# A change to a kernel

A Trainium2 kernel in raw Bass. Each change is traced through the code before it is run; then its result is given, and at the end why.

## The inputs

From the reference program:

~~~python
D_MODEL = 1024
BATCH = 1
SEQ = 1024
DEPTH = 1
CHUNK = 64
HEAD_DIM = 64
N_BRANCH = 4
BRANCH_WIDTH = D_MODEL // N_BRANCH
CONV_WIDTH = 3
SC_WIDTH = BRANCH_WIDTH
SB_HEADS = BRANCH_WIDTH // HEAD_DIM
SB_WIDTH = SB_HEADS * HEAD_DIM
SB_BLOCK = 128
RW_HEADS = BRANCH_WIDTH // HEAD_DIM
RW_WIDTH = RW_HEADS * HEAD_DIM
RW_DECAY_LORA = 64
RW_A_LORA = 64
RW_GATE_LORA = 128
RW_GN_EPS = 64e-5
RW_DECAY_SCALE = math.exp(-0.5)
SG_GROUPS = 4
SG_WIDTH = BRANCH_WIDTH
SG_GROUP_WIDTH = SG_WIDTH // SG_GROUPS
SG_CHUNK = 128
D_FF = ((8 * D_MODEL // 3 + 127) // 128) * 128
RMS_EPS = 1e-6
LN_EPS = 1e-5
SC_OFF = 0
SB_OFF = SC_OFF + 3 * SC_WIDTH
RW_OFF = SB_OFF + 3 * SB_WIDTH
RW_COLS = 3 * RW_WIDTH + RW_DECAY_LORA + RW_A_LORA + RW_GATE_LORA
SG_OFF = RW_OFF + RW_COLS
GATE_OFF = SG_OFF + 2 * SG_WIDTH
IN_COLS = GATE_OFF + N_BRANCH * D_MODEL
D_MIX = D_MODEL
A_HEAD_DIM = 64
A_HEADS = (D_MIX // 2) // A_HEAD_DIM
A_WIDTH = A_HEADS * A_HEAD_DIM
BLOCK = 128
B_HEADS = 8
def setup_inputs(seed=0):
    out = dict(first_inputs(seed))
    for name, value in second_inputs(seed + 1).items():
        if name != "x":
            out[name + "_2"] = value
    return out
def setup_inputs(seed=0):
    import zlib
    import numpy as np
    out = dict(_drawn_inputs(seed))
    spreads = {}
    factors = {'gate_b': 3.707,
     'rw_w2': 4.082,
     'rw_a0': 7.69,
     'rw_k_k': 8.0,
     'rw_k_a': 6.841,
     'rw_gn_g': 7.526,
     'rw_gn_b': 8.0,
     'sg_ln_g': 8.0,
     'sg_ln_b': 8.0,
     'sg_b': 6.434,
     'ffn_norm_g': 2.807,
     'rel_bias_2': 8.0,
     'norm_gain_2': 6.438,
     'a_q_gain_2': 8.0,
     'a_k_gain_2': 8.0,
     'q_c_gain_2': 8.0,
     'kv_c_gain_2': 8.0,
     'qn_gain_2': 8.0,
     'qr_gain_2': 8.0,
     'kn_gain_2': 8.0,
     'kr_gain_2': 8.0}
    for name, (base, spread) in spreads.items():
        noise = np.random.default_rng([zlib.crc32(name.encode()), seed]).standard_normal(out[name].shape)
        drawn = base * np.exp(spread * noise) if base else spread * noise
        out[name] = jnp.asarray(drawn.astype(out[name].dtype))
    for name, factor in factors.items():
        out[name] = (out[name] * factor).astype(out[name].dtype)
    return out
~~~

## The kernel

This version passes the check below. Parts that the changes do not touch are left out, as marked.

~~~python
import math
from contextlib import ExitStack
import numpy as np
import concourse.bass as bass
from concourse import mybir
P = 128
T = 1024
D = 1024
KT = D // P
HALF = 512
NB = T // P
BW = 256
# ... lines 13 to 49 left out
T_BR = 56
# ... lines 51 to 60 left out
P_BR = 56
P_WO = P_BR + 32
# ... lines 63 to 76 left out
def outs_through(t):
    if t < T_BR:
        return t + 1
    if t < T_WO:
        return P_BR + MERGE_ORDER.index((t - T_BR, 3)) + 1
# ... lines 82 to 95 left out
    return P_OUT + (t - T_OUT + 1)
def ffn_block(t):
    n = t - T_FFN
    if n < 4:
        f, u = 0, (0, 3, 4, 5)[n]
    else:
        f, u = 1 + (n - 4) // 6, (n - 4) % 6
        if f == FT // 2:
            u += 1
    if u in (1, 2):
        return "down", 2 * (f - 1), u - 1
    j = 2 * f + (u > 3)
    return "up", P * j + (P * FT if u in (3, 5) else 0)
def block_dmas(t):
    if T_BR <= t < T_WO or t == T_IN2 + IN2_ORDER.index(19) or t == T_UQ:
        return 4
    return 2 if t in (T_UKV, T_UQ + 1) else 1
def loaded_value(t):
    return 16 * sum(block_dmas(s) for s in range(t % 2, t + 1, 2))
def block_columns(t):
    return 768 if T_UQ <= t < T_OUT else 1024
def frees_before(p):
    if p < P_RW:
        return min(p, P_GATE) // 2
    return P_GATE // 2 + (p - P_RW) // 2
EARLY = 1
# ... lines 122 to 128 stand in the diff
    "w_split", "prm_clear", "prm_in", "rel_in", "par_in", "h_ready", "x_out", "gate_ready",
    "y_split", "p_ready", "bias_rows", "bias_out", "at_s", "q_split", "kv_split", "pos_in",
    "at_pt_copied0", "at_pt_copied1", "out_taken", "consts", "wsg_copied", "wsg_ready", "masks", "rk_m", "rk_p", "rk_lv",
    "merge_add", "quads", "causal", "square", "square_used", "col_t", "cols", "x_t",
    "v_turned", "v_taken", "sg_normed", "sg_mixed", "sg_done", "sb_z", "sb_pt_copied",
    "sb_cut", "sb_pt", "sb_y_free", "sb_y", "sb_run",
    "rk_z", "rk_th", "rk_lora", "rk_sig", "rk_kk1", "rk_square", "rk_ss", "rk_max", "rk_rinv", "rk_cum",
    "rk_exp", "rk_bonus", "rk_bonus_p", "rk_vb", "rk_prep", "rk_xg", "rk_mats", "rk_mats_taken",
    "rk_m_p", "rk_x", "rk_x_added", "rk_tok_t", "rk_tok0", "rk_tok1", "rk_diag", "rk_post", "rk_post0",
    "rk_post1", "rk_chain", "rk_local", "rk_state", "rk_y", "rk_y_sb", "rk_yc", "rk_yc_sb", "rk_yc_sq", "rk_var",
    "rk_var_ln", "rk_rstd", "rk_g", "rk_y_done",
    "g_split", "h_split", "bias_p", "n2_sq", "n2_ss", "n2_q", "at_z", "at_o_taken", "at_o",
    "at_p", "at_pt", "at_root", "at_half_gated", "rot", "sines",
    "hn_sq", "hn_ss", "rot_used", "rope_mid", "hn_rt", "mix_high", "c_high", "tiles",
    "out_t", "w_high", "root", "high", "x_turned", "tok_root", "x_scaled", "sc_done", "sg_var", "sg_root",
    "sb_e", "sb_p", "c_first", "silu", "g_raw", "g_high", "angles", "x_normed", "p_free0", "p_free1",
    "x_acc", "scaled", "m_split", "conv_mid", "n2_rt", "mix_split", "w_loaded0", "w_loaded1", "x_in0", "x_in1",
    "gate_stored0", "gate_stored1", "gate_in0", "gate_in1", "gate_in2", "gate_in3", "x_back0",
    "x_back1", "table_in0", "table_in1", "table_in2", "stored0", "stored1", "pool_own", "act_own", "dve_own",
)
def hybrid_layers(nc, x, mix_norm_g, w_in, gate_b, sc_conv_w, sc_out, sb_out, rw_mu, rw_w0, rw_w2,
                  rw_a0, rw_a2, rw_g2, rw_k_k, rw_k_a, rw_r_k, rw_gn_g, rw_gn_b, rw_out, sg_ln_g,
                  sg_ln_b, sg_w, sg_b, sg_out, w_o, ffn_norm_g, w_up, ffn_conv_w, w_down,
                  final_norm_g, positions_2, rel_bias_2, norm_gain_2, w_in_2, a_q_gain_2,
                  a_k_gain_2, q_c_gain_2, w_uq_2, kv_c_gain_2, w_ukv_2, qn_gain_2, qr_gain_2,
                  kn_gain_2, kr_gain_2, w_out_2, bucket_table, rope_freq, out):
# ... lines 155 to 157 left out
    with ExitStack() as ctx:
        base = [-(-nc.sbuf_base // 32) * 32]
        def at(name, shape, dtype, offset):
            return nc.alloc_sbuf_tensor_at(name, shape, dtype, offset=offset)
# ... lines 162 to 191 left out
        X0 = base[0]
        x_t = at("x_t", [P, KT, T], F32, X0)
        W0 = X0 + 32768
# ... lines 195 to 197 left out
        H0 = W0 + 24576
        h_hi = at("h_hi", [P, KT, T], FR, H0)
        h_lo = at("h_lo", [P, KT, T], FR, H0 + 32768)
        A0 = H0 + 65536
        K = 1024
# ... lines 203 to 217 left out
        zr = at("zr", [P, 8, T], F32, X0)
# ... lines 219 to 226 left out
        sb_sig = at("sb_sig", [P, 2, 2, T], F32, X0)
        sb_keep = at("sb_keep", [P, 2, T], F32, X0 + 16 * K)
        sb_run = at("sb_run", [P, 2, T], F32, X0 + 24 * K)
# ... lines 230 to 238 left out
        tok = [NB, P]
        blocks = [2, NB, C]
        a_tok = [at(f"a_tok{ft}", [P] + tok, F32, H0 + o * K) for ft, o in enumerate((0, 52))]
        b_tok = [at(f"b_tok{ft}", [P] + tok, F32, H0 + o * K) for ft, o in enumerate((4, 56))]
        k_tok = [at(f"k_tok{ft}", [P] + tok, F32, H0 + o * K) for ft, o in enumerate((8, 60))]
        v_tok = [at(f"v_tok{ft}", [P] + tok, F32, o) for ft, o in enumerate((H0 + 12 * K, A0 + 28 * K))]
        m_t = at("m_t", [P] + blocks, F32, H0 + 16 * K)
        inv = at("inv", [P] + blocks, F32, H0 + 20 * K)
        m_lv = [at(f"m_lv{z}", [P] + blocks, F32, H0 + (24 + 4 * z) * K) for z in range(2)]
        m_p = at("m_p", [P] + blocks, F32, H0 + 32 * K)
        inv_t = [at(f"inv_t{ft}", [P] + blocks, F32, o) for ft, o in enumerate((H0 + 36 * K, A0 + 16 * K))]
        n_t = [at(f"n_t{ft}", [P] + blocks, F32, o) for ft, o in enumerate((H0 + 40 * K, A0 + 20 * K))]
        rk_t = [at(f"rk_t{ft}", [P] + blocks, F32, o) for ft, o in enumerate((H0 + 44 * K, X0 + 16 * K))]
        rb_t = [at(f"rb_t{ft}", [P] + blocks, F32, o) for ft, o in enumerate((H0 + 48 * K, A0 + 32 * K))]
        nv = [at(f"nv{ft}", [P] + blocks, F32, A0 + o * K) for ft, o in enumerate((36, 52))]
        xa = [at(f"xa{ft}", [P] + blocks, F32, A0 + o * K) for ft, o in enumerate((48, 64))]
        xnv = [at(f"xnv{ft}", [P] + blocks, F32, X0 + o * K) for ft, o in enumerate((8, 12))]
        s_step = [at(f"s_step{ft}", [P, 2, NB, C], F32, A0 + o * K) for ft, o in enumerate((56, 60))]
        s_all = at("s_all", [P, NCH, 2, C], F32, H0 + 24 * K)
        y_sb = [zr[:, ft, :] for ft in range(2)]
        yc = [zr[:, 2 + ft, :] for ft in range(2)]
        yc_sq = [zr[:, 4 + ft, :] for ft in range(2)]
        y_rstd = [at(f"y_rstd{ft}", [P, T], F32, H0 + (28, 44)[ft] * K) for ft in range(2)]
        y_hi = [at(f"y_hi{j}", [P, T], FR, H0 + o * K) for j, o in enumerate((0, 36, 16, 20, 4, 8, 28, 44))]
        y_lo = [at(f"y_lo{j}", [P, T], FR, o * K + (A0 if j < 4 else H0))
                for j, o in enumerate((0, 4, 8, 12, 12, 24, 48, 56))]
# ... lines 265 to 270 stand in the diff
        m_lo = at("m_lo", [P, KT, T], FR, A0 + 32 * K)
        x_back = at("x_back", [P, 2, T], F32, H0 + 56 * K)
        x_mid = at("x_mid", [P, KT, T], F32, A0)
        hid = at("hid", [P, 4, T], F32, A0 + 32 * K)
        g_hi = at("g_hi", [P, 2, T], FR, X0)
        g_lo = at("g_lo", [P, 2, T], FR, X0 + 8 * K)
        q_2 = at("q_2", [P, 4, T], F32, X0)
        k_2 = at("k_2", [P, 4, T], F32, X0 + 16 * K)
        v_2 = at("v_2", [P, NB, 512], F32, A0)
        z_a = at("z_a", [P, 4, T], F32, A0 + 16 * K)
        vt_2 = at("vt_2", [P, 4, T], F32, A0 + 32 * K)
        z_b = at("z_b", [P, 4, T], F32, A0 + 32 * K)
        c_q = at("c_q", [P, 2, T], F32, A0 + 48 * K)
        c_kv = at("c_kv", [P, T], F32, A0 + 56 * K)
        k_rope = at("k_rope", [P, T], F32, A0 + 60 * K)
        nsq = at("nsq", [P, T], F32, A0 + 64 * K)
        nrt = at("nrt", [P, T], F32, A0 + 44 * K)
        sum_0 = ones_row
        sum_1 = at("sum_1", [P, T], F32, A0 + 44 * K)
        in_scale = ones_row
        fin_gain = small[:, 72:80]
        fin_weight = small[:, 88:96]
        mid_sq = at("mid_sq", [P, T], F32, A0 + 64 * K)
        end_sq = at("end_sq", [P, 4, T], F32, X0 + 16 * K)
        pos_i = at("pos_i", [P, T], I32, A0 + 32 * K)
        ang = at("ang", [P, T], F32, A0 + 36 * K)
        turns = at("turns", [P, T], F32, A0 + 40 * K)
        table_0 = w_raw
        table = at("table", [P, 2, 2, T], F32, H0 + 48 * K)
        buckets = at("buckets", [33, 1152], F32, A0 + 56 * K)
        bias_vec = at("bias_vec", [HEADS_A, 1152], F32, A0 + 48 * K)
        att_s = at("att_s", [P, 4, 2, T], F32, H0)
        att_pt = at("att_pt", [P, 2, 2 * NB, P], F32, H0 + 32 * K)
        cq_hi = at("cq_hi", [P, 2, T], FR, H0 + 20 * K)
        cq_lo = at("cq_lo", [P, 2, T], FR, H0 + 28 * K)
        ckv_hi = at("ckv_hi", [P, 1, T], FR, A0 + 64 * K)
        ckv_lo = at("ckv_lo", [P, 1, T], FR, A0 + 56 * K)
        hsq = at("hsq", [P, 2, T], F32, H0)
        hrt = at("hrt", [P, 2, T], F32, H0 + 8 * K)
        rope_tmp = at("rope_tmp", [P, T], F32, H0 + 16 * K)
        k_tmp = at("k_tmp", [P, T], F32, A0 + 64 * K)
        q_rope = at("q_rope", [P, 2, T], F32, H0 + 36 * K)
        k_tile = at("k_tile", [P, 4, 2, T], F32, X0)
        q_tile = [at(f"q_tile{j}", [P, 2, T], F32, o + 8 * K * (j % 2))
                  for j, o in enumerate((H0 + 48 * K, H0 + 48 * K, A0 + 48 * K, A0 + 48 * K))]
        v_b = at("v_b", [P, NB, 512], F32, A0)
        causal = ones_row
        mix_hi = at("mix_hi", [P, KT, T], FR, X0)
        mix_lo = at("mix_lo", [P, KT, T], FR, A0 + 16 * K)
        x_back2 = at("x_back2", [P, 2, T], F32, H0)
        x_out = at("x_out", [P, 2, T], F32, H0 + 8 * K)
        out_tok = at("out_tok", [P, 2, NB, P], F32, H0 + 16 * K)
# ... lines 323 to 334 left out
        def weight_dmas(t):
# ... lines 336 to 338 left out
            if t < T_BR:
                n = IN_ORDER[t] if t < T_GATE else 24 + t - T_GATE if t < T_RW else 12 + RW_ORDER[t - T_RW]
                return [(raw_block(z, 8), tile(w_in[0], P * n))]
            if t < T_WO:
                return [(w_raw[:, z, 256 * n:256 * n + 256].rearrange("p (k c) -> p k c", k=2),
                         tile(w[0], P * (t - T_BR)))
# ... lines 345 to 368 left out
                if t == T_UQ:
                    return ([(place(k, 0, 256, 32), heads(k, 0, 8, C, DQK)) for k in range(2)]
                            + [(place(k, 256, 384, C), heads(k, 0, 2, 0, C)) for k in range(2)])
                return [(place(k, 0, 384, C), heads(k, 2, 6, 0, C)) for k in range(2)]
            return [(raw_block(z, 8), tile(w_out_2[0], P * (t - T_OUT)))]
        class Waits:
            def __init__(self, eng, own):
                self.eng, self.own, self.seen = eng, own, {}
            def __call__(self, name, n=1):
                self.seen[name] = self.seen.get(name, 0) + n
                self.eng.wait_ge(s[name], self.seen[name])
            def after(self, ins):
                ins.then_inc(s[self.own], 1)
                self(self.own)
        def x_square(e, k):
            if e == 0:
                return (cos_t if k % 2 else mid_sq)[:, :]
            return end_sq[:, k % 4, :]
        def x_total(e):
            return (sum_0, sum_1, sum_2)[e][:, :]
        def x_scale(e):
            return (up_scale, in_scale, fin_scale)[e][:, :]
        def slot(p):
            if P_FFN <= p < P_IN2 and p % 4 >= 2:
                return sm[:, 2 * (p % 2):2 * (p % 2) + 2, :].rearrange("p a b -> p (a b)")
            if P_BR <= p < P_BR + EARLY:
# ... lines 395 to 400 stand in the diff
            return sm[:, ch % 2, :].rearrange("p (f u c) -> p f u c", f=2, u=4)[:, :, u, :]
        def slot_frees(p):
            return frees_before(p - 2 if P_FFN + 2 <= p < P_IN2 else p)
        def bank(b):
            if b < 4:
                return sm[:, b, :]
            return gp[:, (b - 4) // 2, HALF * (b % 2):HALF * (b % 2) + HALF]
        PAIRS = 2 * NB
        def sb_chunks(m):
            before = sum(n // 4 + 1 for n in range(m))
            return [(c, before + c) for c in range(m // 4 + 1)]
        def sb_blocks(m, c):
            return [2 * k + hh for k in range(2 * c, min(2 * c + 2, m // 2 + 1)) for hh in range(2)]
        def sb_pieces(step):
            starts = [(m, step - SB_START[m]) for m in range(PAIRS)]
            turns = [(m, step - SB_START[m + 1]) for m in range(PAIRS)]
            return ([(m, c - 1) for m, c in turns if 1 <= c <= m // 4 + 1],
                    [(m, c) for m, c in turns if 0 <= c <= m // 4],
                    [(m, c) for m, c in starts if 0 <= c <= m // 8])
        def sb_scores_through(m, c):
            return sum(2 * (n // 8 + 1) for n in range(m)) + 2 * (c + 1)
        def at_unit(u):
            return u // 8 % 4, BLOCK_ORDER[u % 8]
        def at_chunks(u):
            before = sum(BLOCK_ORDER[n] // 2 + 1 for n in range(u % 8))
            first = PAIR_CHUNKS * (u // 8) + before
# ... lines 427 to 438 left out
        def at_small(kind, u, hh=None):
            c = 96 + 8 * kind + 2 * (u % 4)
            return small[:, c:c + 2] if hh is None else small[:, c + hh:c + hh + 1]
        @block.sync
        def _(sp):
# ... lines 444 to 475 left out
            sp.dma_start(buckets[:, :], bucket_table).then_inc(s["rel_in"], 16)
            sp.dma_start(freq[:, :], rope_freq).then_inc(s["par_in"], 16)
            taps = ffn_conv_w[0].rearrange("w (t p) -> (w t) p", p=P)
            sp.dma_start(prm[:, 1, :], taps[0:P]).then_inc(s["prm_in"], 16)
            sp.dma_start(prm[0:4, 2, :], taps[P:P + 4]).then_inc(s["prm_in"], 16)
            for n, a in enumerate((sg_ln_g[0], sg_ln_b[0])):
                sp.dma_start(row_g[:, n, :], a.partition_broadcast(P)).then_inc(s["par_in"], 16)
            sp.dma_start(lora[0:64, 0, :], rw_w2[0]).then_inc(s["par_in"], 16)
            sp.dma_start(lora[64:128, 0, :], rw_a2[0]).then_inc(s["par_in"], 16)
            sp.dma_start(lora[:, 1, :], rw_g2[0]).then_inc(s["par_in"], 16)
            sp.dma_start(sg_bias[:, :], sg_b[0]).then_inc(s["par_in"], 16)
            sp.dma_start(sg_w_raw[:, :, :], sg_w[0].rearrange("g t s -> t g s")).then_inc(s["par_in"], 16)
            load_weights(1)
            wait("x_turned", 2 * NB)
            sp.dma_start(x_spill, x_t[:, :, :]).then_inc(s["x_out"], 16)
            for t in range(2, T_GATE + 2):
                load_weights(t)
                if t == 4:
                    wait("bias_rows")
                    sp.dma_start(bias_spill, bias_vec[:, :]).then_inc(s["bias_out"], 16)
            for g in range(32):
                load_weights(T_GATE + 2 + g)
                sp.wait_ge(s["gate_ready"], g + 1)
                sp.dma_start(gates_spill[g], gate_out[:, g % 2, :]).then_inc(s[f"gate_stored{g % 2}"], 16)
            for t in range(T_RW + 2, T_BR + 2):
# ... lines 501 to 509 stand in the diff
            sp.wait_ge(s["rk_post"], 3)
            load_gate(0, 0)
            load_gate(0, 1)
# ... lines 513 to 529 stand in the diff
                if d >= 2:
                    p = P_WO + d - 2
                    sp.wait_ge(s[f"p_free{p % 2}"], frees_before(p) + 1)
                sp.dma_start(x_back[:, d % 2, :], x_spill[:, d, :]).then_inc(s[f"x_back{d % 2}"], 16)
                load_weights(T_WO + 2 + d)
            load_weights(T_FFN + 2)
            load_weights(T_FFN + 3)
            with sp.Fori(0, FT // 2 - 1) as i:
                for u in range(6):
                    sp.wait_ge(s["w_split"], 6 * i + (T_FFN + 3 + u))
                    kind, a, *half = ffn_block(T_FFN + 4 + u)
                    if kind == "up":
                        dst, src = raw_block(u % 2, 8), w_up[0][:, bass.ds(2 * P * i + a, P)]
                    else:
                        c = HALF * half[0]
                        dst, src = raw_block(u % 2, 2), w_down[0][bass.ds(2 * P * i + P * a, 2 * P), c:c + HALF]
                    sp.dma_start(dst, src.rearrange("(k p) c -> p k c", p=P)).then_inc(s[f"w_loaded{u % 2}"], 16)
            for t in range(T_IN2 - 2, T_IN2 + 2):
                load_weights(t)
            for t in range(T_IN2 + 2, T_UKV):
                load_weights(t)
                if t == T_IN2 + 12:
                    sp.wait_ge(s["x_normed"], KT)
                    sp.dma_start(x_spill, x_mid[:, :, :]).then_inc(s["x_out"], 16)
                if t == T_IN2 + 3:
                    sp.dma_start(pos_i[:, :], positions_2[0].partition_broadcast(P)).then_inc(s["pos_in"], 16)
# ... lines 556 to 573 left out
            for d in range(KT):
# ... lines 575 to 578 left out
                if d >= 2:
                    p = P_OUT + d - 2
                    sp.wait_ge(s[f"p_free{p % 2}"], frees_before(p) + 1)
# ... lines 582 to 594 left out
        def _(pool):
# ... lines 596 to 612 left out
            def split_weights(t):
# ... lines 614 to 617 left out
                if T_BR < t <= T_WO:
# ... lines 619 to 626 left out
            def fold_mask(n):
                wait.after(pool.tensor_tensor(masks[:, n, :], mask_full[:, 0:C], mask_full[:, C:P], ALU.add))
# ... lines 629 to 650 left out
            pool.tensor_tensor(center, center, ident[:, :], ALU.add).then_inc(s["masks"], 1)
# ... lines 652 to 671 left out
            for t in range(T_RW + 1, T_BR + 1):
                split_weights(t)
            def split_branch(n, y):
                for ft in range(2):
# ... lines 676 to 679 left out
                    pool.tensor_tensor(y_lo[j][:, :], y[:, ft, :], y_hi[j][:, :].bitcast(F32), ALU.subtract) \
                        .then_inc(s["y_split"], 1)
# ... lines 682 to 685 left out
                    if z == 10:
                        pool.wait_ge(s["sc_done"], 1)
                        pool.wait_ge(s["rk_post"], 3)
                        split_branch(0, y_a)
                    if n == 2:
                        pool.wait_ge(s["rk_p"], 2 * (z - 1) - 1)
                    elif n > 2:
                        pool.wait_ge(s["rk_p"], 2 * (z - 2))
                    pool.tensor_tensor(m_lv[n % 2][:, :, :, :].rearrange("p h u c -> p (h u) c"),
                                       m_t[:, :, :, :].rearrange("p h u c -> p (h u) c"),
                                       masks[:, 3 + n, :].unsqueeze(1).to_broadcast([P, NCH, C]),
                                       ALU.mult).then_inc(s["rk_lv"], 1)
            rk_levels(0)
            pool.wait_ge(s["rk_tok_t"], 7)
            for ft in range(2):
                ends = small[:, 32 + 16 * ft:48 + 16 * ft].rearrange("p (u q) -> p q u", q=2)
                for q in range(2):
                    ins = pool.tensor_tensor(s_step[ft][:, q], masks[:, 0, :].unsqueeze(1).to_broadcast([P, NB, C]),
                                             ends[:, q].unsqueeze(2).to_broadcast([P, NB, C]), ALU.mult)
                ins.then_inc(s["rk_diag"], 1)
            rk_levels(1)
            pool.wait_ge(s["rk_lv"], 10)
            pool.wait_ge(s["sg_done"], 4)
            split_branch(1, y_d)
            split_weights(T_BR + 1)
            for q, (d, n) in enumerate(MERGE_ORDER):
# ... lines 712 to 730 stand in the diff
            quads = quad_ones[:, :].rearrange("p (b c) -> p b c", b=4)
            select(quads, [[-32, 4], [0, 32]], 0, 1)
            select(quads, [[32, 4], [0, 32]], 31, -1)
            wait.after(pool.memset(rope_turn[:, :], 0.0))
            turn = rope_turn[:, :].rearrange("p (b h c) -> p b h c", b=4, h=2)
            select(turn[:, :, 1, :], [[-32, 4], [-1, 16]], 0, 1, ALU.not_equal, 1.0)
            select(turn[:, :, 0, :], [[-32, 4], [-1, 16]], -16, 1, ALU.not_equal, -1.0)
            pool.drain().then_inc(s["quads"], 1)
            def accumulate(e, k):
                pool.wait_ge(s["square"], KT * e + k + 1)
                if k == 1:
                    pool.wait_ge(s["square_used"], e)
                else:
                    pool.wait_ge(s["x_acc"], 6 * e + k - 1)
                pool.tensor_tensor(x_total(e), x_square(e, 0) if k == 1 else x_total(e), x_square(e, k), ALU.add) \
                    .then_inc(s["x_acc"], 1)
            for d in range(KT):
                split_weights(T_WO + 2 + d)
                if 1 <= d < KT - 1:
                    accumulate(0, d)
            for t in range(T_FFN + 2, T_IN2 + 1):
                split_weights(t)
            for k in range(1, 4):
                accumulate(1, k)
            split_weights(T_IN2 + 1)
            pool.wait_ge(s["h_split"], 4 * KT)
# ... lines 757 to 803 left out
        def _(pe):
# ... lines 805 to 962 left out
            for z in range(2):
                pe.wait_ge(s[f"p_free{z}"], frees_before(P_GATE))
# ... lines 965 to 1030 left out
            def rk_mats_m(ft):
                pe.wait_ge(s["rk_prep"], ft + 1)
                rk_products(ft, 2, rk_b[ft], rk_a[ft])
                if ft == 0:
                    pe.wait_ge(s["p_free1"], frees_before(P_BR))
# ... lines 1036 to 1038 left out
            def rk_mats_rest(ft):
# ... lines 1040 to 1043 left out
                if ft == 0:
                    pe.wait_ge(s["p_free0"], frees_before(P_BR))
# ... lines 1046 to 1124 left out
            def merge(d, n, halves=(0, 1)):
                t, q = T_BR + d, MERGE_ORDER.index((d, n))
                p = P_BR + q
                if halves[0] == 0:
                    pe.wait_ge(s["w_split"], t + 1)
                    pe.wait_ge(s[f"p_free{p % 2}"], frees_before(p))
                    if 0 < q < EARLY:
                        pe.wait_ge(s[f"p_free{(p - 1) % 2}"], frees_before(p - 1) + 1)
                for half in halves:
                    c = slice(HALF * half, HALF * half + HALF)
                    o = slot(p)[:, c]
                    for k in range(2):
                        if d == 0 and half == 0:
                            wait("y_split")
# ... lines 1139 to 1211 left out
            for ft in range(2):
                pe.wait_ge(s["rk_y_sb"], ft + 1)
                if ft == 1:
                    p = P_BR + EARLY - 1
                    pe.wait_ge(s[f"p_free{p % 2}"], frees_before(p) + 1)
                head_sum(y_sb[ft], 2 * ft, "rk_yc", center)
            for ft in range(2):
# ... lines 1219 to 1221 left out
                head_sum(yc_sq[ft], 2 * ft, "rk_var")
# ... lines 1223 to 1227 left out
            for d, n in MERGE_ORDER[EARLY + 2:]:
# ... lines 1229 to 1280 left out
            for n in range(24):
                if n == 0:
                    follow(T_IN2, P_IN2, h_hi, h_lo, "h_split", 1)
                    for z in range(2):
                        pe.wait_ge(s[f"p_free{z}"], frees_before(P_IN2 + z))
# ... lines 1286 to 1300 left out
                elif 12 <= i < 16:
                    p = P_IN2 + i
                    pe.wait_ge(s[f"p_free{p % 2}"], frees_before(p) + 1)
# ... lines 1304 to 1317 left out
            for z in range(2):
                pe.wait_ge(s[f"p_free{z}"], frees_before(P_LATENT))
# ... lines 1320 to 1374 left out
            def latent(n):
# ... lines 1376 to 1382 left out
                pe.wait_ge(s[f"p_free{p % 2}"], frees_before(p))
# ... lines 1384 to 1417 left out
            for z in range(2):
                pe.wait_ge(s[f"p_free{z}"], frees_before(P_OUT))
# ... lines 1420 to 1429 left out
            def turn_out(d):
                p = P_OUT + d
                pe.wait_ge(s[f"p_free{p % 2}"], frees_before(p) + 1)
# ... lines 1433 to 1438 left out
            for d in range(KT):
                t, p = T_OUT + d, P_OUT + d
                pe.wait_ge(s["w_split"], t + 1)
                pe.wait_ge(s[f"p_free{p % 2}"], frees_before(p))
# ... lines 1443 to 1448 left out
        def _(act):
# ... lines 1450 to 1563 left out
            act.wait_ge(s["p_free0"], frees_before(P_RW) + 1)
# ... lines 1565 to 1583 left out
            act.wait_ge(s["p_free1"], frees_before(P_BR))
# ... lines 1585 to 1601 left out
                    post_0(1, nv[0], 1)
                elif z == 6:
                    post_0(3, xnv[0], 1)
                elif z == 8:
                    post_0(6, nv[1], 1)
            post_0(8, xnv[1], 0)
            def high_weights(t):
                act.wait_ge(s[f"w_loaded{t % 2}"], loaded_value(t))
                act.wait_ge(s["p_ready"], outs_through(t - 2))
                act.copy(w_hi[:, t % 2, :], w_raw[:, t % 2, :]).then_inc(s["w_high"], 1)
            high_weights(T_BR + 1)
            act.wait_ge(s["rk_y"], 1)
            for ft in range(2):
                act.copy(y_sb[ft].rearrange("p (u q c) -> p q u c", q=2, c=C),
                         gp[:, ft, :].rearrange("p (q u c) -> p q u c", q=2, c=C)).then_inc(s["rk_y_sb"], 1)
            for ft in range(2):
                act.wait_ge(s["rk_yc"], ft + 1)
                act.activation(yc_sq[ft], sm[:, 2 * ft:2 * ft + 2, :].rearrange("p a b -> p (a b)"), ACT.Square) \
                    .then_inc(s["rk_yc_sq"], 1)
            for ft in range(2):
                act.wait_ge(s["rk_var"], ft + 1)
                act.activation(y_rstd[ft][:, :], sm[:, 2 * ft:2 * ft + 2, :].rearrange("p a b -> p (a b)"),
                               ACT.Ln, bias=GN_EPS, scale=1.0 / C).then_inc(s["rk_var_ln"], 1)
                act.wait_ge(s["rk_var_ln"], ft + 1)
                act.activation(y_rstd[ft][:, :], y_rstd[ft][:, :], ACT.Exp, scale=-0.5).then_inc(s["rk_rstd"], 1)
            for ft in range(2):
# ... lines 1628 to 1635 stand in the diff
            act.wait_ge(s["cols"], 3)
            wait.after(act.activation(fin_weight, fin_weight, ACT.Ln))
            wait.after(act.activation(fin_weight, fin_weight, ACT.Exp, scale=0.5))
            for d in range(KT):
                p = P_WO + d
                act.wait_ge(s[f"p_free{p % 2}"], frees_before(p) + 1)
                x_high(d, pcol("ffn_g", d))
                x_squared(0, d)
            x_rooted(0)
            def taps(tap, j, i):
                return col[:, bass.ds(2 * i + (ROWS["conv"] + 2 * FT * tap + 2 + j), 1)]
            def first_tap(i, buf, j, p):
                act.wait_ge(s["scaled"], 4 * i + (5 + buf))
                act.activation(hid[:, buf, :], slot(p), ACT.Copy, scale=taps(2, j, i)) \
                    .then_inc(s["c_first"], 1)
            def gate_silu(i, buf, p):
                act.wait_ge(s[f"p_free{p % 2}"], 6 * i + (frees_before(p) + 1))
                act.activation(hid[:, buf, :], hid[:, buf, :], ACT.Silu).then_inc(s["silu"], 1)
            def g_high(i, k):
                act.wait_ge(s["g_raw"], 2 * i + (3 + k))
                act.copy(g_hi[:, k, :], hid[:, 2 * k + 1, :]).then_inc(s["g_high"], 1)
            for n in range(4):
                if n in (1, 3):
                    gate_silu(-1, n - 1, P_FFN + 12 + n - 1)
                first_tap(-1, n, (0, FT, 1, FT + 1)[n], P_FFN + 12 + n)
                if n in (1, 3):
# ... lines 1662 to 1680 left out
            for d in range(KT):
                p = P_IN2 - KT + d
                act.wait_ge(s[f"p_free{p % 2}"], frees_before(p) + 1)
# ... lines 1684 to 1693 left out
            for n in range(24):
# ... lines 1695 to 1712 left out
                if n < 12:
                    act.wait_ge(s[f"p_free{p % 2}"], frees_before(p) + 1)
# ... lines 1715 to 1752 left out
            at = {n: i for i, (n, _, _) in enumerate(NORMED)}
            for n in range(len(LATENT) + 1):
# ... lines 1755 to 1763 left out
                if n in at:
                    i = at[n]
                    act.wait_ge(s[f"p_free{p % 2}"], frees_before(p) + 1)
# ... lines 1767 to 1779 left out
        def _(dve):
# ... lines 1781 to 1812 left out
            wait.after(dve.tensor_scalar(k_a_rest[:, :], col[:, ROWS["k_a"]:ROWS["k_a"] + 2], -1.0, 1.0,
                                         ALU.mult, ALU.add))
            wait.after(dve.tensor_scalar(a_q_scaled[:, :], pcol("a_q"), -0.125, None, ALU.mult))
            wait.after(dve.tensor_scalar(small[:, 64:72], col[:, ROWS["mu"]:ROWS["mu"] + 8], -1.0, 1.0,
                                         ALU.mult, ALU.add))
# ... lines 1818 to 1820 left out
            dve.tensor_scalar(fin_weight, fin_weight, RMS_EPS, None, ALU.add).then_inc(s["cols"], 1)
# ... lines 1822 to 1846 left out
            dve.tensor_tensor(v_sg[:, :, :], v_sg[:, :, :],
                              row_g[:, 1, :].unsqueeze(1).to_broadcast([P, NB, BW]), ALU.add) \
# ... lines 1849 to 1854 left out
            def gate_mixed(b):
# ... lines 1856 to 1859 left out
                wait.after(dve.tensor_tensor(mixed, mixed, sg_bias_t[:, ft, :].unsqueeze(1).to_broadcast([P, 4, P]),
                                             ALU.add))
# ... lines 1862 to 1864 left out
            for n in range(2):
                t = IN_ORDER.index(4 + n)
# ... lines 1867 to 1871 left out
                dve.wait_ge(s[f"p_free{t % 2}"], frees_before(t) + 1)
                wait.after(dve.tensor_scalar(acc, cx, pcol("sc_w", 4 + n), None, ALU.mult))
                for shift in (1, 2):
                    wait.after(dve.scalar_tensor_tensor(
                        acc[:, shift:T], cx[:, 0:T - shift], pcol("sc_w", 4 - 2 * shift + n),
                        acc[:, shift:T], ALU.mult, ALU.add))
# ... lines 1878 to 1891 left out
            def rk_shift(i):
                j, done = RW_ORDER[i], f"p_free{i % 2}"
                dve.wait_ge(s["rk_z"], i + 1)
                dve.scalar_tensor_tensor(zr[:, j, 1:T], gp[:, i % 2, 0:T - 1], pcol("mu", j), zr[:, j, 1:T],
                                         ALU.mult, ALU.add).then_inc(s[done], 1)
                dve.wait_ge(s[done], frees_before(P_RW + i) + 1)
# ... lines 1898 to 1907 left out
            def prep_decay(ft):
                dve.wait_ge(s["rk_sig"], 2 * ft + 1)
                wait.after(dve.tensor_tensor_scan(rk_l[:, :], ones_row[:, :], rk_f[ft][:, :], 0.0, ALU.mult, ALU.add))
                dve.tensor_tensor(rk_lx[:, :], rk_l[:, :], rk_f[ft][:, :], ALU.subtract).then_inc(s["rk_cum"], 1)
                dve.wait_ge(s["rk_sig"], 2 * ft + 2)
                wait.after(dve.tensor_scalar(rk_b[ft][:, :], rk_a[ft][:, :], pcol("k_a", ft), k_a_rest[:, ft:ft + 1],
                                             ALU.mult, ALU.add))
# ... lines 1915 to 1934 left out
            def prep_ends(ft):
# ... lines 1936 to 1939 left out
                dve.tensor_scalar(rk_vb[ft], rk_vb[ft], pcol("gn_b", ft), None, ALU.add)
# ... lines 1941 to 1965 left out
            def rk_mats_m(ft):
# ... lines 1967 to 1972 left out
                for x in (inv, inv_t[ft]):
                    dve.tensor_tensor(flat(x), flat(x), mask(0), ALU.add).then_inc(s["rk_mats_taken"], 1)
# ... lines 1975 to 1981 left out
            def rk_rounds(ft, beside):
                dve.wait_ge(s["rk_mats_taken"], 5 * ft + 2)
                for n in range(1, 6):
# ... lines 1985 to 1987 left out
                    for hh in range(2):
# ... lines 1989 to 1991 left out
                        if n < 5:
                            dve.tensor_tensor(inv[:, hh], inv[:, hh], eight(2 + hh), ALU.add)
                        dve.tensor_tensor(inv_t[ft][:, hh], inv_t[ft][:, hh], eight(4 + hh), ALU.add) \
# ... lines 1995 to 2006 left out
            def post_step(ft, n):
                dve.wait_ge(s["rk_diag"], ft + 1)
                dve.wait_ge(s["rk_post"], n)
                dve.tensor_tensor(flat(s_step[ft]), flat(s_step[ft]), chunks(gp[:, 1, :]), ALU.add) \
                    .then_inc(s["rk_post1"], 1)
            def post_q(ft, n, z):
                dve.wait_ge(s["rk_post"], n)
                zq = zr[:, ft, :].rearrange("p (u q c) -> p q u c", q=2, c=C)
                dve.tensor_tensor(zq, zq, gp[:, z, :].rearrange("p (q u c) -> p q u c", q=2, c=C), ALU.add) \
                    .then_inc(s["rk_post1"], 1)
            def post_1(n):
                if n == 0:
                    post_xa(0, 2)
                elif n == 1:
                    post_step(0, 4)
                elif n == 2:
                    post_q(0, 5, 1)
            dve.wait_ge(s["masks"], 1)
            rk_mats_m(0)
            rk_mats_rest(0)
            rk_rounds(0, tokens_1)
            rk_mats_rest(1)
            rk_rounds(1, post_1)
            post_xa(1, 7)
            post_step(1, 9)
            post_q(1, 10, 0)
            def merge_low(d):
                wait("high")
                dve.tensor_tensor(m_lo[:, d, :], merged[:, d % 2, :], m_hi[:, d, :].bitcast(F32),
                                  ALU.subtract).then_inc(s["m_split"], 1)
            def gate_product(q):
                d, n = MERGE_ORDER[q]
                if d >= 2 and n == 0:
                    wait("m_split")
                p = P_BR + q
# ... lines 2042 to 2050 stand in the diff
                    merge_low(d - 1)
            gate_product(0)
            for ch in range(NCH - 1):
                dve.wait_ge(s["rk_chain"], ch + 1)
                dve.tensor_copy(s_all[:, ch + 1, :, :], state_place(ch)).then_inc(s["rk_state"], 1)
            def y_low(ft):
                wait("high")
                dve.tensor_tensor(y_lo[6 + ft][:, :], y_c[:, ft, :], y_hi[6 + ft][:, :].bitcast(F32),
                                  ALU.subtract).then_inc(s["y_split"], 1)
            for ft in range(2):
                dve.wait_ge(s["rk_yc_sq"], ft + 1)
                dve.tensor_copy(yc[ft], sm[:, 2 * ft:2 * ft + 2, :].rearrange("p a b -> p (a b)")) \
                    .then_inc(s["rk_yc_sb"], 1)
            dve.wait_ge(s["rk_yc_sb"], 2)
            def normed(ft):
                dve.wait_ge(s["rk_rstd"], ft + 1)
                wait.after(dve.tensor_tensor(yc[ft], yc[ft], y_rstd[ft][:, :], ALU.mult))
                wait.after(dve.scalar_tensor_tensor(yc[ft], yc[ft], pcol("gn_g", ft), rk_vb[ft], ALU.mult, ALU.add))
                dve.wait_ge(s["rk_g"], ft + 1)
                dve.tensor_tensor(y_c[:, ft, :], yc[ft], sm[:, 2 * ft:2 * ft + 2, :].rearrange("p a b -> p (a b)"),
                                  ALU.mult).then_inc(s["rk_y_done"], 1)
            gate_product(1)
# ... lines 2073 to 2083 stand in the diff
                p = P_WO + d
                dve.wait_ge(s["p_ready"], p + 1)
                dve.wait_ge(s[f"x_back{d % 2}"], 16 * (d // 2 + 3))
                dve.tensor_tensor(x_mid[:, d, :], gp[:, p % 2, :], x_back[:, d % 2, :], ALU.add) \
                    .then_inc(s[f"p_free{p % 2}"], 1)
                x_low(d, pcol("ffn_g", d))
            def taps(tap, j, i):
                return col[:, bass.ds(2 * i + (ROWS["conv"] + 2 * FT * tap + 2 + j), 1)]
            def conv(i, buf, j, p):
                ps = slot(p)
                dve.wait_ge(s["p_ready"], 12 * i + (p + 1))
                dve.tensor_tensor(ps, ps, up_scale[:, :], ALU.mult).then_inc(s["scaled"], 1)
                dve.wait_ge(s["c_first"], 4 * i + (5 + buf))
                dve.scalar_tensor_tensor(hid[:, buf, 1:T], ps[:, 0:T - 1], taps(1, j, i), hid[:, buf, 1:T],
                                         ALU.mult, ALU.add).then_inc(s["conv_mid"], 1)
                dve.wait_ge(s["conv_mid"], 4 * i + (5 + buf))
                dve.scalar_tensor_tensor(hid[:, buf, 2:T], ps[:, 0:T - 2], taps(0, j, i), hid[:, buf, 2:T],
                                         ALU.mult, ALU.add).then_inc(s[f"p_free{p % 2}"], 1)
            def glu(i, k, p):
                dve.wait_ge(s[f"p_free{p % 2}"], 6 * i + (frees_before(p) + 1))
                dve.wait_ge(s["silu"], 2 * i + (3 + k))
                g = hid[:, 2 * k + 1, :]
                dve.tensor_tensor(g, hid[:, 2 * k, :], g, ALU.mult).then_inc(s["g_raw"], 1)
                dve.wait_ge(s["g_high"], 2 * i + (3 + k))
                dve.tensor_tensor(g_lo[:, k, :], g, g_hi[:, k, :].bitcast(F32), ALU.subtract) \
                    .then_inc(s["g_split"], 1)
            def add_down(i, u, p, last=False):
                for j in range(4):
# ... lines 2112 to 2115 left out
                    for z in range(2):
                        dve.wait_ge(s[f"p_free{z}"], 6 * i + (frees_before(p) - 2))
                    dve.tensor_tensor(x_mid[:, d, :], x_mid[:, d, :], slot(p + j), ALU.add) \
# ... lines 2119 to 2152 left out
            def add_rope(view, place, tmp):
# ... lines 2154 to 2157 left out
                dve.tensor_tensor(view, view, tmp, ALU.add).then_inc(s["rot_used"], 1)
            dve.wait_ge(s["root"], 2)
            for n in range(24):
# ... lines 2161 to 2174 left out
                elif n == 3:
                    wait.after(dve.tensor_scalar(turns[:, :], ang[:, :], 1.0 / (2 * math.pi), ROUND, ALU.mult, ALU.add))
                    wait.after(dve.tensor_scalar(turns[:, :], turns[:, :], -ROUND, None, ALU.add))
                elif n == 4:
                    for part in TURN:
                        wait.after(dve.scalar_tensor_tensor(ang[:, :], turns[:, :], -part, ang[:, :],
                                                            ALU.mult, ALU.add))
# ... lines 2182 to 2186 left out
                elif n == 10:
                    dve.wait_ge(s["x_normed"], KT)
                    wait.after(dve.tensor_scalar(sin_t[:, :], ang[:, :], -PI_IN, PI_IN, ALU.max, ALU.min))
                    wait.after(dve.tensor_scalar(ang[:, :], ang[:, :], math.pi / 2, None, ALU.add))
                elif n == 11:
                    wait.after(dve.tensor_scalar(turns[:, :], ang[:, :], math.pi, -2 * math.pi, ALU.is_gt, ALU.mult))
                    wait.after(dve.tensor_tensor(ang[:, :], ang[:, :], turns[:, :], ALU.add))
# ... lines 2194 to 2205 left out
            def attention(units, table_of, s_buf, pt_buf, gate, step):
                def scores(u, hh):
# ... lines 2208 to 2210 left out
                    dve.tensor_tensor_reduce(
                        out=s_buf[:, u % 4, hh, 0:w],
                        in0=sm[:, 2 * hh:2 * hh + 2, :].rearrange("p a b -> p (a b)")[:, 0:w],
                        in1=tab[:, T - w:T], scale=1.0, scalar=3e38, op0=ALU.add, op1=ALU.min,
# ... lines 2215 to 2272 left out
            def q_roped(j, pieces):
                for r in pieces:
                    dve.wait_ge(s["n2_q"], 11 + 6 + 2 * j + r // 2 + 1)
                    rows = slice(32 * r, 32 * r + 32)
                    ins = dve.tensor_tensor(q_tile[2 * j + r // 2][(C, 32)[r % 2]:(C, 32)[r % 2] + 32, r % 2, :],
                                            q_rope[rows, j, :], rope_tmp[rows, :], ALU.add)
                return ins
            at = {n: i for i, (n, _, _) in enumerate(NORMED)}
# ... lines 2281 to 2307 left out
            for z in range(2):
                dve.wait_ge(s[f"p_free{z}"], frees_before(P_OUT))
            wait("causal")
            attention(range(UNITS, 2 * UNITS), lambda u, hh: causal, att_s, att_pt, z_b, 1)
            for d in range(KT):
# ... lines 2313 to 2317 left out
                dve.tensor_tensor(x_out[:, d % 2, :], gp[:, p % 2, :], x_back2[:, d % 2, :], ALU.add) \
# ... lines 2319 to 2325 left out
def shape_tables():
# ... lines 2327 to 2331 left out
    count = sum(((dist >= 0) & (dist % d == 0) & (dist <= w)).astype(int)
# ... lines 2333 to 2338 left out
def kernel(**inputs):
# ... lines 2340 to 2344 left out
    for name in _INS + ["bucket_table", "rope_freq"]:
        a = {"bucket_table": table, "rope_freq": freq}.get(name)
        a = np.ascontiguousarray(inputs[name] if a is None else a)
# ... lines 2348 to 2353 left out
~~~

## The check

Each version is built for the chip and then run in the instruction-level simulator with its race detector on. The run must end, and the outputs must be finite and agree with the reference within bounds. A version can fail by a data race, a semaphore race, a deadlock, NaN or inf, wrong values, a read of memory that it has not written, or a refusal by the build. The simulator fills memory that was never written with NaN and refuses most reads of bytes that still belong to an earlier tile.

## Change 1, to the kernel above

~~~diff
--- before.py
+++ after.py
@@ -122,7 +122,7 @@
 MERGE_ORDER = [(0, 0), (0, 1), (1, 0), (1, 1), (0, 2), (1, 2), (0, 3), (1, 3)] + \
     [(d, n) for d in range(2, KT) for n in range(4)]
 def merge_adds(q):
-    return sum(n > 0 for _, n in MERGE_ORDER[:q + 1])
+    return sum(n > 1 for _, n in MERGE_ORDER[:q + 1])
 PRM_DMAS = 15 + 6 + 2
 PAR_DMAS = 2 + 6
 SEMS = (
@@ -265,6 +265,7 @@
         gate_in = [at(f"gate_in{n}", [P, T], F32, o) for n, o in enumerate((
             A0 + 24 * K, H0 + 40 * K, A0 + 64 * K, A0 + 28 * K))]
         gate_first = at("gate_first", [P, T], F32, A0 + 36 * K)
+        gate_second = [at(f"gate_second{n}", [P, T], F32, o) for n, o in ((2, H0 + 60 * K), (3, X0 + 20 * K))]
         merged = at("merged", [P, 2, T], F32, A0 + 16 * K)
         gated = [at(f"gated{z}", [P, T], F32, H0 + o * K) for z, o in enumerate((52, 32))]
         m_hi = at("m_hi", [P, KT, T], FR, X0)
@@ -395,6 +396,8 @@
                 return sm[:, 2:4, :].rearrange("p a b -> p (a b)")
             return gp[:, p % 2, :]
         def gate_place(d, n):
+            if n >= 2 and d == 1:
+                return gate_second[n - 2]
             return gate_first if n == 0 and d < 2 else gate_in[n]
         def state_place(ch):
             u = ch // 2 % 4
@@ -501,9 +504,9 @@
                 load_weights(t)
             for z in range(2):
                 sp.wait_ge(s[f"gate_stored{z}"], 16 * 16)
-            def load_gate(d, n):
-                if d:
-                    p = P_BR + MERGE_ORDER.index((d - 1, n))
+            def load_gate(d, n, user=None):
+                if user is not None:
+                    p = P_BR + MERGE_ORDER.index((user, n))
                     sp.wait_ge(s[f"p_free{p % 2}"], frees_before(p) + 1)
                 sp.dma_start(gate_place(d, n)[:, :], gates_spill[8 * BRANCH_GATES[n] + d]) \
                     .then_inc(s[f"gate_in{n}"], 16)
@@ -513,17 +516,18 @@
             load_weights(T_BR + 2)
             sp.wait_ge(s["rk_post"], 10)
             load_gate(0, 2)
-            load_gate(1, 0)
-            load_gate(1, 1)
+            load_gate(1, 0, 0)
             sp.wait_ge(s["rk_y"], 1)
             load_gate(0, 3)
+            load_gate(1, 2)
+            load_gate(1, 1, 0)
+            sp.wait_ge(s["rk_var"], 2)
+            load_gate(1, 3)
             load_weights(T_BR + 3)
-            load_gate(1, 2)
-            load_gate(1, 3)
             sp.wait_ge(s["rk_y_done"], 2)
             for d in range(2, KT):
                 for n in range(4):
-                    load_gate(d, n)
+                    load_gate(d, n, d - 1)
                 load_weights(T_BR + 2 + d)
             sp.wait_ge(s["p_ready"], P_WO)
             for d in range(KT):
@@ -712,19 +716,17 @@
                 if q == EARLY:
                     pool.wait_ge(s["rk_y"], 1)
                     split_branch(2, y_b)
-                if n == 0:
-                    if d >= 2:
+                if n < 2:
+                    if d >= 2 and n == 0:
                         split_weights(T_BR + d + 1)
                     continue
                 p = P_BR + q
                 pool.wait_ge(s[f"p_free{p % 2}"], frees_before(p) + 1)
-                if n == 1:
-                    pool.wait_ge(s[f"p_free{(p - 1) % 2}"], frees_before(p - 1) + 1)
-                else:
-                    pool.wait_ge(s["merge_add"], merge_adds(q - 1))
+                if merge_adds(q) > 1:
+                    pool.wait_ge(s["merge_add"], merge_adds(q) - 1)
                 pool.tensor_tensor(merged[:, d % 2, :], merged[:, d % 2, :], gated[q % 2][:, :], ALU.add) \
                     .then_inc(s["merge_add"], 1)
-                if (d, n) == (0, 3):
+                if (d, n) == (1, 2):
                     split_weights(T_BR + 2)
             split_weights(T_WO + 1)
             wait.after(pool.memset(quad_ones[:, :], 1.0))
@@ -1628,8 +1630,8 @@
                 act.wait_ge(s["rk_y_done"], ft + 1)
                 act.copy(y_hi[6 + ft][:, :], y_c[:, ft, :]).then_inc(s["high"], 1)
             for d in range(KT):
-                if d:
-                    high_weights(T_BR + d + 1)
+                if d < KT - 1:
+                    high_weights(T_BR + d + 2)
                 act.wait_ge(s["merge_add"], merge_adds(MERGE_ORDER.index((d, 3))))
                 act.copy(m_hi[:, d, :], merged[:, d % 2, :]).then_inc(s["high"], 1)
             logs_and_exps()
@@ -2042,9 +2044,13 @@
                 dve.wait_ge(s["p_ready"], p + 1)
                 dve.wait_ge(s[f"gate_in{n}"], 16 * (d + 1))
                 o = merged[:, d % 2, :] if n == 0 else gated[q % 2][:, :]
-                if n and q >= 3:
+                if n and q >= 2 and merge_adds(q - 2):
                     dve.wait_ge(s["merge_add"], merge_adds(q - 2))
                 dve.tensor_tensor(o, slot(p), gate_place(d, n)[:, :], ALU.mult).then_inc(s[f"p_free{p % 2}"], 1)
+                if n == 1:
+                    for z in (p - 1, p):
+                        dve.wait_ge(s[f"p_free{z % 2}"], frees_before(z) + 1)
+                    wait.after(dve.tensor_tensor(merged[:, d % 2, :], merged[:, d % 2, :], gated[q % 2][:, :], ALU.add))
                 if d == 1 and n == 3:
                     merge_low(0)
                 if d >= 2 and n == 1:
@@ -2073,11 +2079,11 @@
             gate_product(2)
             for ft in range(2):
                 normed(ft)
-            gate_product(3)
+            dve.wait_ge(s["y_split"], 6)
             for ft in range(2):
                 y_low(ft)
-                gate_product(4 + ft)
-            for q in range(6, 4 * KT):
+                gate_product(3 + ft)
+            for q in range(5, 4 * KT):
                 gate_product(q)
             merge_low(KT - 1)
             for d in range(KT):
~~~

### Trace

1. The diff, hunk by hunk.
 - `merge_adds(q)` counts n > 1 instead of n > 0, which retargets every `merge_add` wait.
 - `gate_second[0]` (n = 2) is put at H0+60K and `gate_second[1]` (n = 3) at X0+20K, 4 KiB each. `gate_place(1, 2)` and `gate_place(1, 3)` use them.
 - `load_gate` takes a `user`. The SP order becomes (0,2), (1,0), `rk_y` 1, (0,3), (1,2), (1,1), `rk_var` 2, (1,3), `load_weights(T_BR + 3)`, `rk_y_done` 2.
 - Pool skips n = 1, waits `merge_add` at `merge_adds(q) - 1`, and moves `split_weights(T_BR + 2)` to after (1,2).
 - Act runs `high_weights(T_BR + d + 2)` one tile ahead.
 - DVE makes the n = 1 add itself; `gate_product(3)` moves behind a `y_split` 6 wait and beside `y_low`.

2. Counts. MERGE_ORDER gives q0 (0,0), q1 (0,1), q2 (1,0), q3 (1,1), q4 (0,2), q5 (1,2), q6 (0,3), q7 (1,3), q8 (2,0), q9 (2,1), q10 (2,2), q11 (2,3). New `merge_adds` is 0,0,0,0,1,2,3,4,4,4,5,6 and ends at 16. Pool increments at q4, 5, 6, 7, 10, 11 and so on. At q4 there is no wait, at q5 it waits for 1, at q6 for 2, at q10 for 4. Each wait is one below its own increment, so none is out of reach.

3. Does the Pool add at q4 see `merged[0]` complete? Pool waits for `p_free` of q4, which DVE increments in gate_product(4). DVE waited on its own semaphore (`wait.after`) after the q1 add and the q3 add, both earlier in its program. The q4 product starts afterwards, so the value Pool waits for carries the adds with it.

4. `gated` slots. q1 and q3 use gated[1], q4 gated[0], q5 gated[1], q6 gated[0], q7 gated[1]. Product q3 overwrites gated[1], read by DVE's q1 add, which `wait.after` has completed. Product q5 overwrites what the q3 add read, likewise completed. At q6 the wait is `merge_adds(4)` = 1 and gated[0] was read by the Pool add of q4. At q7 the wait is 2, the q5 add. At q9 gated[1] needs the q7 add: `merge_adds(7)` = 4. At q10 gated[0] was last used by q6, and `merge_adds(8)` = 4 covers it. At q11 gated[1] was read by the DVE add of q9, completed. At q14 (n = 2) the wait is `merge_adds(12)` = 6, which covers q10. This closes.

5. `merged[d % 2]` reuse. Product q8 writes merged[0], read by Act's m_hi copy and by merge_low(0). `wait("m_split")` in `gate_product` for n = 0, d >= 2 remains, and merge_low(0) runs at q7 in DVE order. merge_low itself waits `high`. For q12 (3,0), merge_low(1) runs at q9. merge_low follows the m_hi copy through `high`. Ordered.

6. The `p_free` waits after n = 1. With P_BR = 56, p-1 and p have different parities. frees_before(z)+1 counts the frees up to z. DVE increments every product, so q0 and q1 are both finished before the add reads merged and gated. For q3, z = p2, p3: finished. No deadlock, as the products precede. `wait.after` uses dve_own, with its running count.

7. Act waits. For d = 0, `merge_adds(6)` = 3; the increments are q4, q5, q6, and Pool issues them in order, so `merge_add` >= 3 includes q6. For d = 1 the count is 4 and for d = 2 it is 6. Correct.

8. Act `high_weights`. It was T_BR+d+1 for d >= 1 and is now T_BR+d+2 for d = 0..6, so tiles T_BR+2..T_BR+8 = T_WO are the same set as before. The one for d waits `p_ready` >= `outs_through(T_BR + d)`, which for d = 0 is P_BR + 6 + 1, the product of q6. It also waits w_loaded of T_BR+2, loaded by SP early. Does q6's matmul depend on Act? It needs y_hi[6..7], whose copies Act issued before this loop, and w_hi of T_BR. For d = 1, T_BR+3 waits `outs_through(T_BR + 1)` = P_BR + 8, q7 on PE, before Act makes m_hi(1). q7 needs slot(p) freed from q5, a DVE product at q5, which needs `merge_adds(3)` = 0. For d = 2, T_BR+4 waits `p_ready` for q11, which needs q9 freed by DVE; DVE before q9 must pass merge_low(0) (`high` of m_hi 0, already issued at d = 0) and q8 `m_split`. merge_low(1), after q9's product, needs m_hi(1) from Act d = 1, before this wait. For general d, PE's (d,3) needs the free of (d,1), whose product precedes merge_low(d-1), and m_hi(d-1) is issued earlier on Act. Before (d,0), DVE needs merge_low(d-2), from an earlier `high`. No cycle is seen.

9. Pool `split_weights(T_BR + 2)` after (1,2), q5. Its body is partly hidden, but it consumes w_hi from `high_weights(T_BR + 2)`, which Act issues when q6's output is ready. Pool is then at q5 with q6 not yet added; q6's output needs q4's free by DVE and w_split of T_BR, done. Act's order is `high_weights(T_BR + 2)`, then `merge_add` 3. Pool waits for Act's w_high, then adds q6, then Act's wait passes. Does the lo split need all of T_BR's matmuls finished? Those end at q6, which matches `p_ready`. For d >= 2 and n == 0, at q8 Pool runs `split_weights(T_BR + 3)`, needing Act d = 1, which follows m_hi(0) after `merge_add` 3, present. It then waits p_ready q7. At q12 `split_weights(T_BR + 4)` needs Act's `high_weights` at d = 2, after m_hi(1) at count 4, present.

10. Is the w_high order the same? Tiles still rise one by one. `load_weights(T_BR + 3)` on SP now follows `rk_var` 2. It overwrites w_raw slot 1 after split T_BR+1, done before the merges. `load_weights(T_BR + 4)` sits in the d = 2 loop after load_gate(2, n, 1) waits for q2, q3, q5, q7 frees. It needs the split of T_BR+2, issued by Pool between q5 and q6. q7's free needs `merge_adds(5)` = 2. No cycle.

11. SP gates. load_gate(1,0,0) waits for q0's free, since gate_first is shared. load_gate(1,1,0) waits for q1's free. Does q1's product depend on anything SP issues later? gate_product(1) is issued after DVE's `normed` definition; it needs `p_ready` of q1 and gate_in1 16. PE's q1 comes after EARLY = 1, in `MERGE_ORDER[EARLY:EARLY+2]` perhaps, in lines left out; before the change load_gate(1,1) also waited for it, before (0,3). `rk_var` 2 needs the yc_sq chain, and PE's `rk_yc` ft = 1 wants q0 freed. gate_in2 counts (0,2) = 16 then (1,2) = 32. Two DMAs may share the semaphore in flight: (0,2) goes out after `rk_post` 10 and (1,2) after `rk_y` 1, with no wait on (0,2)'s completion. The Trainium skill's DMA page says that when two DMAs in flight share one semaphore, a wait for the first count can be filled by the second's increments. DVE's q4 waits gate_in2 >= 16.

12. Does something order them? Previously, load_gate(1,2) carried a wait for the free of (0,2)'s product (q4), and that product waited gate_in2 16. Now no `user` is given, so that wait is gone. After (0,2) SP waits for q0's free and `rk_y`; neither depends on gate_in2. The same holds for gate_in3: (0,3) is issued after `rk_y`, (1,3) after `rk_var` 2, while q6, the only reader of count 16, runs later. So nothing orders (1,2)'s increments after DVE's `wait_ge(s["gate_in2"], 16)` or after (0,2)'s completion.

13. Memory of the new buffers. H0+60K aliases k_tok[1] (H0+60K) and sits past y_lo[7] (H0+56K, 4 KiB). k_tok[1] is read by the chain before `rk_y`. X0+20K is zr column 5, yc_sq[1]; its last reader is head_sum to `rk_var` 2, waited. y_lo[6] at H0+48K and gated[0] at H0+52K stay clear. m_hi row 5 at X0+20K is written at d = 5, after q7 was read.

14. Weighing. Waits and slots of `merged`, `gated` and weights close. The `gate_in2` and `gate_in3` semaphores lose the wait that kept their two loads apart. Whether the chip usually delivers (0,2) first is immaterial. The forecast is a semaphore race on gate_in2, at q4's wait or at the second DMA's issue, ahead of any wrong value.

Verdict before the run: it fails with a semaphore race (chance of passing: 15 in 100).

### Result

The version passed the check.

## Why change 1 passed

A near version failed with a semaphore race:

~~~text
SemaphoreRace: DVE (I-15378) increments semaphore 108:y_split from 6 to 7 and is not ordered after PE (I-7806)'s wait for it >= 5, which can be met by Pool (I-1306) (incremented it to 5) and also by this update: on hardware the wait may pass after either.
~~~

From that version to this one:

~~~diff
--- before.py
+++ after.py
@@ -528,5 +528,5 @@
             for d in range(2, KT):
                 for n in range(4):
-                    load_gate(d, n, 0 if d == 2 and n >= 2 else d - 1)
+                    load_gate(d, n, d - 1)
                 load_weights(T_BR + 2 + d)
             sp.wait_ge(s["p_ready"], P_WO)
@@ -2080,4 +2080,5 @@
             for ft in range(2):
                 normed(ft)
+            dve.wait_ge(s["y_split"], 6)
             for ft in range(2):
                 y_low(ft)
~~~

The tightest place is `y_split`. Its increments are meant to come as Pool 1 to 6, from three `split_branch` calls, then DVE 7 and 8, from `y_low`. PE waits twice per branch of d = 0, so its waits for (0, 2) are >= 5 and >= 6.

In the kernel before the change, Pool ran `split_branch(2, y_b)` at q = 1 and then made the first `merge_add`. `gate_product(3)`, placed before `y_low`, waited for `merge_adds(1)` = 1, so DVE stood behind Pool's sixth increment. The change moves the n = 1 add to DVE and makes `merge_adds(1)` 0, so that indirect order disappears.

`dve.wait_ge(s["y_split"], 6)` puts it back. With all six Pool increments made, DVE's updates cannot stand in for the fifth or sixth.

The near version lacks that line. It also lets the loads of (2, 2) and (2, 3) wait only for the frees of (0, 2) and (0, 3), but the message names neither of them. Its message names DVE's increment "from 6 to 7" against PE's wait ">= 5", met by Pool's increment or by DVE's. The deciding rule is the message's: an increment that could also meet an earlier wait must be ordered after that wait or after the increments that the wait counted.

The shared `gate_in2` and `gate_in3` loads drew no report. Both loads coming from SP in order would not order their writes. The pass does not settle the chip.

The trace in hindsight. Steps 12 and 14 took the missing SP wait between `load_gate(0, 2)` and `load_gate(1, 2)` for a likely checker report, at 15 in 100 for a pass. The missing SP wait is real in the printed code. The Trainium skill's DMA page says that two DMAs in flight can fill one count, and the chip was not run. What was assumed without a check is that the simulator reports it. The pass disagrees.

`y_split` was the place no step worked through. Step 1 lists `dve.wait_ge(s["y_split"], 6)` and nothing later asks why it is there. Step 2 recounted `merge_adds` but followed only the waits that remain. Comparing the old `if n and q >= 3` at q = 3, which waited for 1, with the new condition, where `merge_adds(1)` is 0, shows a removed DVE wait on Pool. It had also ordered `split_branch(2, y_b)` before `y_low`.

To carry over. When an add moves from one engine to another and its semaphore count is redefined, list each wait that vanishes and ask which other semaphore's increments it had kept in order, here Pool's and DVE's on `y_split`.
